# A change to a kernel

A Trainium2 kernel in raw Bass. Each change is traced through the code before it is run; then its result is given, and at the end why.

## The inputs

From the reference program:

~~~python
D_MODEL = 2048
BATCH = 1
SEQ = 256
DEPTH = 2
GRID_W = 64
D_MIX = D_MODEL
N_MIXERS = 4
D_GROUP = D_MIX // N_MIXERS
HEAD_DIM = 64
N_NA_HEADS = D_GROUP // HEAD_DIM
N_RET_HEADS = D_GROUP // HEAD_DIM
N_FFT_GROUPS = 4
FFT_GROUP_DIM = D_GROUP // N_FFT_GROUPS
NA_KH_MAX = 8
NA_KW = 16
RET_CHUNK = 128
CONV_WIDTH = 31
ROPE_BASE = 10000.0
EPS = 1e-6
N_IN_PIECES = 13
D_IN = N_IN_PIECES * D_GROUP
CTX_LEN = 256
N_MIXERS_2 = 2
N_POOL_LAYERS = (DEPTH + N_MIXERS_2 - 1) // N_MIXERS_2
N_MLA_LAYERS = DEPTH // N_MIXERS_2
POOL_WIDTH = D_MODEL
POOL_GROUPS = 4
POOL_GROUP_DIM = POOL_WIDTH // POOL_GROUPS
POOL_WINDOWS = (2, 4, 8, 16)
MLA_HEADS = 16
Q_LORA_RANK = 512
KV_LORA_RANK = 512
QK_NOPE_DIM = 128
QK_ROPE_DIM = 64
V_HEAD_DIM = 128
MLA_WIDTH = MLA_HEADS * V_HEAD_DIM
MLA_IN_WIDTH = Q_LORA_RANK + KV_LORA_RANK + QK_ROPE_DIM + MLA_WIDTH
MLA_SCALE = (QK_NOPE_DIM + QK_ROPE_DIM) ** -0.5
Q_BLOCK = 128
NORM_EPS = 1e-6
_drawn_inputs = setup_inputs
def setup_inputs(seed=0):
    out = dict(first_inputs(seed))
    for name, value in second_inputs(seed + 1).items():
        if name != "x":
            out[name + "_2"] = value
    return out
def setup_inputs(seed=0):
    import zlib
    import numpy as np
    out = dict(_drawn_inputs(seed))
    spreads = {}
    factors = {'norm_g': 8.0,
     'b_ada': 5.537,
     'na_rel_bias': 8.0,
     'conv_b': 8.0,
     'conv_ln_g': 8.0,
     'conv_ln_b': 8.0,
     'final_g': 29.602,
     'ada_b_2': 11.691,
     'pool_b_grp_2': 42.521,
     'mla_q_norm_2': 10.513,
     'post_norm_2': 3.232,
     'pool_scale_2': 4.172,
     'mla_kv_norm_2': 3.258}
    for name, (base, spread) in spreads.items():
        noise = np.random.default_rng([zlib.crc32(name.encode()), seed]).standard_normal(out[name].shape)
        drawn = base * np.exp(spread * noise) if base else spread * noise
        out[name] = __import__('jax').numpy.asarray(drawn.astype(out[name].dtype))
    for name, factor in factors.items():
        out[name] = (out[name] * factor).astype(out[name].dtype)
    return out
~~~

## The kernel

This version passes the check below. Parts that the changes do not touch are left out, as marked.

~~~python
import math
from contextlib import ExitStack
import numpy as np
import concourse.bass as bass
from concourse import mybir
F32 = mybir.dt.float32
F32R = mybir.dt.float32r
BF16 = mybir.dt.bfloat16
ALU = mybir.AluOpType
ACT = mybir.ActivationFunctionType
MUL, ADD, SUB, MAX = ALU.mult, ALU.add, ALU.subtract, ALU.max
D = 2048
KB = 1024
F_X, F_G, NA_Q, NA_K, NA_V, NA_G, R_Q, R_K, R_V, R_G, CV_A, CV_B, CV_G = range(13)
M_FFT, M_NA, M_RET, M_CV = range(4)
# ... lines 16 to 25 left out
    def t(key, l, col, n=4):
        return [(key, l, col + i * 128) for i in range(n)]
    def w(key, l, col, ks=range(4)):
# ... lines 29 to 57 left out
class Queue:
# ... lines 59 to 76 left out
    def emit(self, e):
        seen = {}
        for i, (fn, waits) in enumerate(self.ops):
# ... lines 80 to 92 left out
class Core:
    NRAW, NHI = 6, 3
    def __init__(self, nc, ctx, io):
        self.nc, self.ctx, self.io = nc, ctx, io
        sem = lambda n: ctx.enter_context(nc.semaphore(n))
        self.T, self.A, self.V, self.P, self.S = (Queue(sem("q_" + n)) for n in ("pe", "act", "dve", "pool", "sp"))
        self.slots = {}
        self.views = {}
        self.mem = {}
        self.bank = {b: [] for b in range(8)}
# ... lines 103 to 113 left out
        end = self.o_ms + 2048
# ... lines 115 to 120 left out
        self.hi = [self.sb(self.o_hi + i * 8 * KB, [128, 2048], F32R) for i in range(self.NHI)]
        self.act_r = self.sb(self.o_a, [128, 2, 2, 16, 256], F32R)
        self.act_f = self.sb(self.o_a, [128, 2, 2, 16, 256])
        self.t_act = [[None] * 16, [None] * 16]
# ... lines 125 to 133 left out
        self.row = self.sb(self.o_ms, [128, 512])
        self.ps = [ctx.enter_context(nc.psum_tensor(f"ps{i}", [128, 512], F32)) for i in range(8)]
        self.ident = self.cst[:, C_ID:C_ID + 128]
        self.ones = self.cst[:, C_ONE:C_ONE + 128]
        self.xs = nc.dram_tensor("xs", [128, 4096], F32).ap()
        self.ys = nc.dram_tensor("ys", [3, 128, 2048], F32).ap()
        self.units, self.jobs, self.lanes, self.later = [], {}, [], []
        self.t_row = self.t_spill = self.t_tab_used = None
        self.keys, self.nkey, self.nada = plan(), 0, 0
    def sb(self, off, shape, dtype=F32):
        base, end = next(r for r in self.regions if r[0] <= off < r[1])
        if (base, dtype) not in self.views:
            width = (end - base) // (2 if dtype == BF16 else 4)
            self.views[base, dtype] = self.nc.alloc_sbuf_tensor_at(f"m{len(self.views)}", [128, width], dtype, offset=16512 + base)
        size, n = 2 if dtype == BF16 else 4, math.prod(shape[1:])
        a = (off - base) // size
        assert off + n * size <= end
        v = self.views[base, dtype][:, a:a + n]
        names = [f"d{i}" for i in range(len(shape) - 1)]
        return v.rearrange(f"p ({' '.join(names)}) -> p {' '.join(names)}", **dict(zip(names, shape[1:]))) if len(names) > 1 else v
    def Z(self, i):
        return self.o_z + i * 4 * KB
    def O(self, i):
        return self.o_a + 32 * KB + i * 4 * KB
    def take(self, *names):
        w = []
        for n in names:
            assert self.mem.get(n, []) is not None, n
            w += self.mem.get(n, [])
            self.mem[n] = None
        return w
    def give(self, tokens, *names):
        for n in names:
            self.mem[n] = list(tokens)
# ... lines 168 to 171 left out
    def col(self, i, n=1):
        return self.wc[:, i:i + n]
    def vcol(self, name, i, n=1):
        return self.vec[:, VEC[name] + i:VEC[name] + i + n]
    def half(self, b, h):
        return self.ps[b][:, h * 256:h * 256 + 256]
    def dma(self, dst, src, slot, *w):
        if slot not in self.slots:
            self.slots[slot] = Slot(self.ctx.enter_context(self.nc.semaphore("d_" + slot)))
# ... lines 181 to 186 left out
    def act(self, dst, src, f, *w, **kw):
        want = self.TABLES.get(f, self.table)
        if want != self.table:
            self.table = want
            self.A.add(lambda e: e.preload_act_table_set(want), ())
        return self.A.add(lambda e: e.activation(dst, src, f, **kw), w)
    def copy(self, dst, src, *w, **kw):
        return self.act(dst, src, ACT.Copy, *w, **kw)
    def tt(self, dst, a, b, op, *w, q=None):
        return (q or self.V).add(lambda e: e.tensor_tensor(dst, a, b, op), w)
# ... lines 197 to 204 left out
    def stt(self, dst, a, s, b, op0, op1, *w):
        return self.V.add(lambda e: e.scalar_tensor_tensor(out=dst, in0=a, scalar=s, in1=b, op0=op0, op1=op1), w)
# ... lines 207 to 210 left out
    def mm(self, dst, l, r, start, stop, *w):
        return self.T.add(lambda e: e.matmul(dst, l, r, start=start, stop=stop), w)
    def tr(self, dst, src, *w):
        return self.T.add(lambda e: e.transpose(dst, src, self.ident), w)
    def mm3(self, dst, wh, wl, ah, al, start, stop, moving, *w):
        if moving:
            self.mm(dst, wh, ah, start, False, *w)
            self.mm(dst, wh, al, False, False)
            return self.mm(dst, wl, ah, False, stop)
        self.mm(dst, ah, wh, start, False, *w)
        self.mm(dst, al, wh, False, False)
        return self.mm(dst, ah, wl, False, stop)
    def split(self, hi, lo, src, *w):
        t = self.copy(hi, src, *w)
        return self.tt(lo, src, hi.bitcast(F32), SUB, t)
# ... lines 226 to 237 stand in the diff
            src = self.io["wm"][self.nkey]
            self.nkey += 1
        u = Unit(src, width, pe, post, ticks)
        self.units.append(u)
        return u
    def pe_tn(self, b, off, n, rhs, toks, free, done):
# ... lines 244 to 303 left out
    def ada_batch(self, whats, pairs, done=None, interleave=False):
        order = [(w, i) for i in range(16) for w in whats] if interleave else [(w, i) for w in whats for i in range(16)]
        jobs = []
        for w, i in order:
            fin = (lambda w=w: done(w)) if done and i == 15 else None
            jobs.append(Ada(self.io["wa"][self.nada], w, i, pairs, fin))
            self.nada += 1
        return jobs
    def spread(self, jobs, first, last):
        n = last - first + 1
        for i, a in enumerate(jobs):
            self.jobs.setdefault(first + i * n // len(jobs), []).append(a)
# ... lines 316 to 324 left out
        a.tok = t
# ... lines 326 to 355 left out
        state.update(high=0, low=0, ada=0)
# ... lines 357 to 406 left out
        self.src, self.width, self.pe, self.post, self.ticks, self.boundary = src, width, pe, post, ticks, None
class Ada:
    def __init__(self, src, what, i, pairs, done):
        self.src, self.width, self.what, self.i, self.pairs, self.done = src, 2048, what, i, pairs, done
class Mod:
    def __init__(self, k, bias, l, norm, post=None):
        self.k, self.bias, self.norm = k, VEC[bias] + l * 48, VEC[norm] + l * 16
# ... lines 414 to 416 left out
    def col(self, what, i):
        return self.k.col(self.at[what] + i)
# ... lines 419 to 428 left out
def log_sigmoid(k):
    x = k.vcol("logits", 0, 32)
    k.lg = k.cols(32)
    tmp = k.sb(k.o_ms, [128, 5, 32])
# ... lines 433 to 440 left out
    t = k.ts(p, u2, 1.0 / 19, 1.0 / 17, MUL, ADD, t)
# ... lines 442 to 444 left out
    t = k.tt(p, p, u, MUL, t)
    t = k.V.add(lambda e: e.tensor_scalar_min(a, x, 0.0), [t])
    k.t_lg = k.stt(k.col(k.lg, 32), p, -2.0, a, MUL, ADD, t)
class Layer:
# ... lines 449 to 455 stand in the diff
    def h_rhs(self, s, kt):
        return self.k.act_r[:, 0, s, kt, :]
    def h_lhs(self, s, kt, blk):
        return self.k.act_r[:, 0, s, kt, blk * 128:blk * 128 + 128]
    def h_tok(self, kt):
        return self.k.t_act[0][kt]
    def o_rhs(self, s, kt):
        return self.k.act_r[:, 1, s, kt, :]
# ... lines 464 to 469 left out
    def build(self):
        k, l = self.k, self.l
        self.begin = len(k.units)
# ... lines 473 to 493 left out
        if l:
            self.values("r_v", R_V, "O7", k.O(7))
        self.piece("na_g", NA_G, "Z3", k.Z(3), ACT.Silu)
        self.s = [k.sb(k.Z(1), [128, 4, 256], F32R), k.sb(k.Z(0), [128, 4, 256], F32R)]
        self.piece("r_g", R_G, "Z3", k.Z(3), ACT.Silu)
        self.pointwise()
        last = self.piece("cv_g", CV_G, "O3", k.O(3), ACT.Silu)
        post = last.post
        def h_done():
            post()
# ... lines 504 to 510 stand in the diff
        self.out_narrow()
        self.end = len(k.units) - 1
        k.lanes.append([self.begin - 4 if l else 3, self.fetch_positions(), None])
        k.lanes.append([side, self.side(), None])
        k.lanes.append([conv, self.conv(), None])
        k.lanes.append([side, self.gates(), None])
        k.lanes.append([len(k.units) - 15, self.fetch_x(), None])
# ... lines 518 to 521 left out
    def first_pieces(self):
        k, tok = self.k, self.tok
        bb = {NA_V: (0, 1), F_X: (2, 3), R_V: (4, 5)}
# ... lines 525 to 553 left out
        self.have[name] = []
# ... lines 555 to 558 left out
    def values(self, name, p, mem, off):
        k, bb = self.k, self.next_banks(2)
        for kq in range(4):
            u = k.unit(("win", self.l, kq, p * 512),
                       k.pe_kf(bb, self.h_lhs, self.h_tok, kq * 4, kq == 0, kq == 3, lambda blk, t: self.tok.__setitem__((p, blk), t)))
        u.post = lambda: self.evict_values(name, p, bb, mem, off)
    def wide_t(self, name, p, mem, off):
        k, bb = self.k, self.next_banks(4)
# ... lines 567 to 577 left out
    def piece(self, name, p, mem, off, f=ACT.Copy, nbs=range(4), **kw):
        k = self.k
        for nb in nbs:
# ... lines 581 to 584 left out
            if nb % 2:
                def post(b=b, nb=nb):
                    w = k.take(mem) if nb == 1 else []
                    if nb == 1:
                        self.have[name] = []
                    t = k.act(k.sb(off, [128, 2, 512])[:, nb // 2, :], k.ps[b][:, :], f, self.tok[p, nb], w, **kw)
                    k.bank[b] = [t]
# ... lines 592 to 604 stand in the diff
        tok = {}
# ... lines 606 to 614 stand in the diff
        k, bb = self.k, self.next_banks(2)
        tok = {}
        def post():
            w = k.take("Z2")
            f = k.sb(k.Z(2), [128, 2, 512])
            self.have["pw"] = []
            for i in range(2):
                t = k.copy(f[:, i, :], k.ps[bb[i]][:, :], tok[2 * i + 1], w)
                k.bank[bb[i]] = [t]
# ... lines 624 to 627 left out
    def conv(self):
        k, l = self.k, self.l
        a, g = k.sb(k.Z(0), [128, 4, 256]), k.sb(k.Z(3), [128, 4, 256])
        yield from self.wait_for("cv_b")
# ... lines 632 to 636 left out
        acc = a
# ... lines 638 to 640 left out
        for j in range(31):
            for c in range(4):
# ... lines 643 to 648 left out
                else:
                    p = prod[j % 3]
                    ta = k.copy(p[:, :], src, tu, pads, tp.get(j - 3), scale=wv)
                    t[c] = tp[j] = k.tt(acc[:, c, :], acc[:, c, :], p[:, :], ADD, ta, t[c], q=k.P)
            yield
        b = 6
        k.give([t[2], t[3]], "Z2")
        sq = k.sb(k.Z(1), [128, 4, 256])
        yield from self.bank_free(b)
        yield 1
        for c in range(4):
            tm = k.mm(k.half(b, 0), k.ones, acc[:, c, :], c == 0, c == 3, t[c], k.bank[b] if c == 0 else None)
# ... lines 661 to 667 stand in the diff
        yield 0
        w = k.take("Z2")
        r = k.sb(k.Z(2), [128, 256])
        tr, tl = k.rstd(r[:, :], k.half(b, 1), 1.0 / 512, tm, w)
        k.bank[b] = [tl]
        self.bank_busy[b] = False
        tn = k.tt(acc[:, :, :], acc[:, :, :], bc(r[:, :]), MUL, tr, tq)
        k.give([tn], "Z2")
# ... lines 676 to 688 left out
    def fourier(self):
        k = self.k
        x, cs = k.sb(k.Z(8), [128, 2, 512]), k.sb(k.Z(9), [128, 2, 512])
        f = k.sb(k.Z(4), [128, 4, 512])
        yield from self.wait_for("f_x")
# ... lines 694 to 708 left out
        for pair in range(2):
# ... lines 710 to 715 left out
            hi, lo = (self.y[s][:, 2 * pair:2 * pair + 2, :].rearrange("p a b -> p (a b)") for s in range(2))
# ... lines 717 to 721 left out
    def attention(self):
        k, l = self.k, self.l
        yield from self.wait_for("na_q", "na_k", "na_v")
        qT, kT, v = k.sb(k.O(2), [128, 4, 256]), k.sb(k.O(6), [128, 4, 256]), k.sb(k.O(3), [128, 2, 512])
        bias = [k.sb(k.Z(9) + i * 1536, [128, 384]) for i in range(2)]
# ... lines 727 to 732 left out
        t_bias, t_s, t_max, t_exp, t_tr, t_pt, t_pv, t_ob, t_turn = ({} for _ in range(9))
# ... lines 734 to 740 left out
        done = []
        for n in range(14):
# ... lines 743 to 752 left out
            if n % 2 and 0 <= p - 1 < 4:
                t = k.copy(o[:, p - 1, :], k.half(7, 1), t_turn[p - 1], w_o, t_ob.get(p))
                k.bank[7] = k.bank[7] + [t]
                done.append(t)
            h = n - 1
            if 0 <= h < 8:
                s, pp, c, cs = k.ps[4 + h % 2], pr[h % 2], c_max(h), c_sum(h // 2) + h % 2
                for i in range(2):
                    t_max[h] = k.ttr(pp[:, i, :], s[:, i * 256:i * 256 + 256], bias[h % 2][:, i * 128:i * 128 + 256], -3.0e38, ADD, MAX,
# ... lines 762 to 772 stand in the diff
                for i in range(2):
                    t_s[h] = k.mm(k.half(4 + h % 2, i), qT[r, j, (1 - i) * 128:(2 - i) * 128], kT[r, j, :], True, True,
                                  self.have["na_q"], self.have["na_k"], k.bank[4 + h % 2])
            h = n - 3
            if 0 <= h < 8:
                for i in range(2):
                    for kb in range(2):
                        t_pv[h] = k.mm(k.ps[7][:, i * 128 + h % 2 * 64:i * 128 + h % 2 * 64 + 64], pt[h % 2][:, kb, (1 - i) * 128:(2 - i) * 128],
                                       v[:, kb, h * 64:h * 64 + 64], kb == 0, kb == 1, t_pt[h], self.have["na_v"], k.bank[7])
# ... lines 782 to 799 left out
    def retention(self):
        k, l = self.k, self.l
        yield from self.wait_for("r_q", "r_k", "r_v")
        rq, rk, tmp, v = k.sb(k.Z(5), [128, 4, 256]), k.sb(k.Z(6), [128, 4, 256]), k.sb(k.Z(7), [128, 4, 256]), k.sb(k.O(7), [128, 2, 512])
# ... lines 804 to 806 left out
        o, sq, rr = k.sb(k.O(6), [128, 2, 512]), k.sb(k.O(2), [128, 2, 512]), k.sb(k.Z(7), [128, 2, 512])
        t_ex = k.dma(ex[:, :], k.io["tab"][:, T_EXP:T_EXP + 768], "m1", k.take("Z4"))
        w_tmp, w_dm, w_sd, w_o, w_sq = k.take("Z7"), k.take("Z9"), k.take("Z8"), k.take("O6"), k.take("O2")
# ... lines 810 to 813 left out
        for name, r in (("r_q", rq), ("r_k", rk)):
# ... lines 815 to 818 left out
            t1 = []
# ... lines 820 to 823 left out
            t2 = k.tt(r[:, :, :], r[:, :, :], bc(cos, 4), MUL, t, self.have[name], k.t_tab, q=k.P)
# ... lines 825 to 827 left out
        def decay(h):
            d = dm[h % 2]
            lf, lb = k.col(k.lg + l * 16 + h), k.col(k.lg + l * 16 + 8 + h)
            w = [t_ex, k.t_lg, t_sd[h - 2] if h > 1 else w_dm]
            a = k.act(d[:, 128:384], ex[:, 128:384], ACT.Exp, w, scale=lf)
            c = k.act(d[:, 0:128], ex[:, 384:512], ACT.Exp, w, scale=lb)
            c = k.act(d[:, 384:512], ex[:, 512:640], ACT.Exp, w, scale=lb)
            t_d[h] = k.tt(d[:, 128:256], d[:, 128:256], d[:, 384:512], MUL, a, c, q=k.P)
        decay(0)
        decay(1)
        t_raw, t_sq = [], []
        for n in range(5):
            if n:
                for h in (2 * n - 2, 2 * n - 1):
                    x = dm[h % 2]
                    d = bass.AP(x.tensor, x.offset, [x.ap[0], [128, 2], [1, 256]])
# ... lines 844 to 852 stand in the diff
                        r, j = slice(h % 2 * 64, h % 2 * 64 + 64), h // 2
                        t_s[h] = k.mm(k.half(4 + h % 2, i), rk[r, j, (1 - i) * 128:(2 - i) * 128], rq[r, j, :], True, True, t_rot, k.bank[4 + h % 2])
            if n:
                for h in (2 * n - 2, 2 * n - 1):
                    r, j = slice(h % 2 * 64, h % 2 * 64 + 64), h // 2
                    for i in range(2):
                        t_o[h] = k.mm(k.ps[7][r, j % 2 * 256:j % 2 * 256 + 256], v[:, 1 - i, h * 64:h * 64 + 64], sd[h % 2][:, i, :],
                                      i == 0, i == 1, t_sd[h], self.have["r_v"], k.bank[7] if h % 4 < 2 else None)
# ... lines 861 to 874 left out
        for i in range(2):
            t1, tl = k.rstd(rr[:, i, :], k.ps[4 + i][:, :], 1.0 / 64, tm[i], t_rot)
            k.bank[4 + i] = [tl]
            self.have["o_r"].append(k.tt(o[:, i, :], o[:, i, :], rr[:, i, :], MUL, t1, t_raw[i]))
        k.give(self.have["o_r"], "Z7")
        k.give(tm, "O2")
    def side(self):
        yield from self.fourier()
        yield from self.attention()
        yield from self.retention()
# ... lines 885 to 900 stand in the diff
            yield
        src = k.io["x"] if self.l == 0 else k.xs
        self.t_x = [k.dma(k.sb(k.Z(c), [128, 1024])[:, :], src[:, c * 1024:c * 1024 + 1024], f"x{c}", k.take(f"Z{c}"), k.t_spill) for c in range(4)]
        self.w_sq = k.take("Z4", "Z5")
    def residual(self, nb, y, w):
# ... lines 906 to 930 stand in the diff
        def post():
# ... lines 932 to 939 stand in the diff
        u.post = post
    def out_narrow(self):
        k, tok = self.k, self.tok
        for nb in range(4, 16):
            b = (4, 5, 0, 1, 2, 3)[nb // 2 - 2]
            u = k.unit(("wout_t", self.l, nb * 128),
                       k.pe_tn(b, nb % 2 * 256, 256, self.o_rhs, self.o_tok, nb % 2 == 0, lambda t, nb=nb: tok.__setitem__(("out", nb), t)))
            if nb % 2:
                def post(b=b, nb=nb):
# ... lines 949 to 955 stand in the diff
def x_flat(k, c):
    return k.sb(k.Z(c), [128, 1024])[:, :]
def dram_chunk(x, c):
    return x[:, c * 1024:c * 1024 + 1024]
def start(k, mod):
    t_x = [k.dma(x_flat(k, c), dram_chunk(k.io["x"], c), f"x{c}", k.take(f"Z{c}")) for c in range(4)]
    k.t_cst = k.dma(k.cst[:, :], k.io["cst"], "cst")
    t = k.dma(k.crow[0][:, :], k.io["crows"][0:1, :].to_broadcast([128, D]), "row0")
# ... lines 964 to 968 left out
    for c in range(4):
        q = k.sb(k.Z(4 + c), [128, 4, 256])
        tq = k.act(q[:, :, :], x_chunk(k, c)[:, :, :], ACT.Square, t_x[c], w)
        for i in range(4):
            t = k.mm(k.half(7, 0), k.ones, q[:, i, :], c == 0 and i == 0, c == 3 and i == 3, tq, k.t_cst)
    k.give([t], "Z4", "Z5", "Z6", "Z7")
    t_r, tl = k.rstd(k.row[:, 0:256], k.half(7, 0), 1.0 / D, t, k.t_lg)
    k.bank[7] = [tl]
    k.take("h")
# ... lines 978 to 984 stand in the diff
    for j in range(16):
        jobs[2 * j].done = None
# ... lines 987 to 1000 stand in the diff
        k.t_spill.append(t)
        k.give([t, k.t_row], f"Z{c}")
# ... lines 1003 to 1037 stand in the diff
    t2 = k.stt(rb, k.half(6, 1), 1.0 / D, rb, MUL, MUL, t2, tl)
# ... lines 1039 to 1046 stand in the diff
        k.t_row = k.tt(x, x, ra.unsqueeze(1).to_broadcast([128, 4, 256]), MUL, th)
        k.t_spill.append(k.dma(dram_chunk(k.xs, c), x_flat(k, c), f"xs{c}", k.t_row))
        k.give([k.t_spill[c]], f"Z{c}")
    k.give(t + [k.t_row], "Z4", "Z5")
class PoolLayer:
    def __init__(self, k, lat, ctx):
        self.k, self.lat, self.ctx = k, lat, ctx
        self.tok, self.t_u, self.t_p, self.t_grp, self.t_sg, self.t_y, self.t_win = {}, {}, {}, {}, {}, {}, {}
# ... lines 1055 to 1058 left out
        self.pl = k.sb(k.Z(2), [128, 4, 2, 256], F32R)
        self.plf = k.sb(k.Z(2), [128, 4, 2, 256])
        self.sg = k.sb(k.Z(4), [128, 4, 512])
        self.y2 = k.sb(k.Z(0), [128, 2, 16, 256])
        self.sq = [k.sb(k.Z(8) + i * 2 * KB, [128, 512]) for i in range(2)]
        self.acc = k.sb(k.Z(9), [128, 512])
# ... lines 1065 to 1077 left out
    def wide(self, key, post):
        k, bb = self.k, self.next_banks(4)
# ... lines 1080 to 1088 left out
        for nb in blocks:
# ... lines 1090 to 1092 left out
    def build(self):
        k = self.k
        self.begin = len(k.units)
        for g in range(4):
# ... lines 1097 to 1102 left out
            bb = self.next_banks(4)
# ... lines 1104 to 1110 left out
        self.end = len(k.units) - 1
# ... lines 1112 to 1118 left out
        k.bank[b] = [self.t_u[g, nb]]
# ... lines 1120 to 1124 left out
        k.bank[b] = [self.t_sg[g, nb]]
# ... lines 1126 to 1154 left out
    def evict_p(self, g, bb):
# ... lines 1156 to 1158 left out
        for nb in range(4):
            sg = self.sg[:, nb, :]
            if g < 3:
                dst, y, gate = sg, k.ps[bb[nb]][:, :], sg
            else:
                dst, y, gate = k.act_f[:, :, 1, 12 + nb, :], k.ps[bb[nb]][:, :].rearrange("p (h t) -> p h t", h=2), sg.rearrange("p (h t) -> p h t", h=2)
# ... lines 1165 to 1174 left out
    def halves(self, kt, t):
        k = self.k
        f, hi, lo, s = k.act_f[:, :, 1, kt, :], k.act_r[:, :, 0, kt, :], k.act_r[:, :, 1, kt, :], k.vcol("pool_scale_2", kt)
        t = k.copy(hi, f, t, self.w_y, scale=s)
        k.t_act[0][kt] = k.t_act[1][kt] = k.stt(lo, f, s, hi.bitcast(F32), MUL, SUB, t)
    def reload(self):
        k = self.k
        k.t_act[0], k.t_act[1] = [None] * 16, [None] * 16
# ... lines 1183 to 1191 left out
    def evict_o(self, nb, b, tok):
# ... lines 1193 to 1200 left out
        elif nb < 15:
            self.t_acc = self.t_sq[nb % 2] = k.tt(self.acc[:, :], self.acc[:, :], q[:, :], ADD, t, self.t_acc, q=k.P)
        else:
            self.t_sq15 = t
        for h, m in enumerate((self.ctx, self.lat)):
            self.t_y2[h, nb] = k.copy(self.y2[:, h, nb, :], k.half(b, h), tok, self.w_y2, m.t["gate"], scale=m.col("gate", nb))
        k.bank[b] = [self.t_y2[1, nb]]
def pool_to_mla(k, p, lat, ctx):
    x_in = [k.sb(k.o_row + i * 4 * KB, [128, 4, 256]) for i in range(2)]
# ... lines 1210 to 1216 stand in the diff
        t_in[i] = k.dma(x_in_flat[i % 2][:, :], dram_chunk(k.xs if h else k.io["ctx"], c), f"xi{i % 2}",
                        t_used[i - 2] if i > 1 else st["row0"], k.t_spill[c] if h else None)
    def begin():
        st["row0"] = k.take("row0")
        fetch(0)
# ... lines 1222 to 1237 stand in the diff
        r = k.sb(k.Z(9) + 2 * KB + h * KB, [128, 256])
        t_r, tl = k.rstd(r[:, :], k.half(b, 0), 1.0 / D, t)
        k.bank[b] = [tl]
        return r[:, :], t_r, tl
    def boundary():
        b, = p.next_banks(1)
        k.mm(k.ps[b][:, :], k.ones, p.acc[:, :], True, False, p.t_acc, k.bank[b])
        t = k.mm(k.ps[b][:, :], k.ones, p.sq[1][:, :], False, True, p.t_sq15)
        st["row"], tl = k.rstd(k.row[:, :], k.ps[b][:, :], 1.0 / D, t, k.t_row)
        k.bank[b] = [tl]
# ... lines 1248 to 1274 stand in the diff
    def __init__(self, k, lat):
        self.k, self.lat = k, lat
        self.tok, self.bank_n = {}, 0
        o, flat = k.o_a, lambda off: k.sb(off, [128, 4, 256])
        self.gT = k.sb(k.Z(4), [128, 16, 256])
# ... lines 1280 to 1282 left out
        self.sq = {256: flat(k.o_row), 512: k.sb(k.o_row, [128, 4, 512])}
        self.kr = k.sb(k.o_j, [128, 512])
        self.tmp = k.sb(k.o_j + 2 * KB, [128, 2, 256])
# ... lines 1286 to 1291 left out
        self.y2 = k.sb(k.Z(0), [128, 16, 256])
# ... lines 1293 to 1316 left out
    def build(self):
        k = self.k
        self.begin = len(k.units)
        def gate(first, dst, y, t):
# ... lines 1321 to 1323 left out
        bb = self.banks(4)
# ... lines 1325 to 1338 left out
        two = lambda x, nb: x[:, nb - 1:nb + 1, :].rearrange("p a b -> p (a b)")
# ... lines 1340 to 1361 left out
        for nb in range(4):
# ... lines 1363 to 1377 left out
        for nb in range(4, 16):
# ... lines 1379 to 1383 left out
        self.end = len(k.units) - 1
# ... lines 1385 to 1387 left out
        b, row = 7, k.row[:, 0:n]
# ... lines 1389 to 1391 left out
        t_r, tl = k.rstd(row, k.ps[b][:, 0:n], 1.0 / 512, t, k.t_row)
        k.bank[b] = [tl]
# ... lines 1394 to 1399 left out
        t1 = k.copy(self.kr[:, :], k.ps[b][:, :], self.tok["kr",], k.t_junk)
        k.bank[b] = [t1]
# ... lines 1402 to 1416 left out
        before = lambda d: [d[4 * g - 5]] if g > 1 else []
        bq = self.banks(2)
        places = lambda bb: [(bb[0], 0), (bb[0], 256), (bb[1], 0), (bb[1], 256)]
        two = lambda x, i: x[:, 2 * i:2 * i + 2, :].rearrange("p a b -> p (a b)")
# ... lines 1421 to 1436 left out
        def values(blk, t):
            self.t_v[g, blk] = k.copy(self.v[g % 2][:, blk, :], k.ps[bk[blk]][:, :], t, self.w_h, before(self.t_o))
            k.bank[bk[blk]] = [self.t_v[g, blk]]
            self.tok["v", g, blk] = t
# ... lines 1441 to 1463 left out
        st = k.cols(20)
        t_max, t_exp, t_tr, t_pt, t_ob, t_turn = ({} for _ in range(6))
# ... lines 1466 to 1531 left out
        k.t_row = t_turn[15]
    def evict_o(self, nb, y, b, last):
# ... lines 1534 to 1538 left out
        acc = k.sb(k.Z(9) + 2 * KB, [128, 256])
# ... lines 1540 to 1549 left out
        k.bank[b] = [self.t_y2[nb]]
    def finish(self):
        k = self.k
        acc, sq = k.sb(k.Z(9) + 2 * KB, [128, 256]), k.sb(k.Z(9) + KB, [128, 256])
        k.mm(k.half(6, 0), k.ones, acc[:, :], True, False, self.t_acc, k.bank[6])
        t = k.mm(k.half(6, 0), k.ones, sq[:, :], False, True, self.t_sq15)
        t_r, _ = k.rstd(k.row[:, 0:256], k.half(6, 0), 1.0 / D, t, k.t_row)
        done = []
# ... lines 1558 to 1563 left out
def program(nc, io):
    ctx = ExitStack()
    with ctx:
        k = Core(nc, ctx, io)
        k.na_st = k.cols(16)
        l0m, l1m = Mod(k, "b_ada", 0, "norm_g"), Mod(k, "b_ada", 1, "norm_g")
        pl, pc, ml, mc = (Mod(k, "ada_b_2", i, "pre_norm_2", "post_norm_2") for i in (0, 0, 1, 1))
        start(k, l0m)
        l0 = Layer(k, 0, l0m)
        l1 = Layer(k, 1, l1m)
        pool = PoolLayer(k, pl, pc)
        mla = MlaLayer(k, ml)
        def done(*mods):
            def f(what):
                w = k.V.last()
                for m in mods:
                    m.finish(what)
                return w
            return f
        def change_row(i, which, w):
# ... lines 1584 to 1589 left out
            k.lanes.append([0, load(), None])
        def gate1(what):
            change_row(0, 2, done(l1m)(what))
        def mla_ss(what):
            w = done(ml, mc)(what)
            if what == "gs":
                k.give([w], "row0")
# ... lines 1597 to 1606 stand in the diff
        def end0():
            layer_to_layer(k, l0, l1)
            change_row(1, 1, None)
        k.units[l0.end].boundary = end0
        k.units[l1.end].boundary = lambda: layer_to_pool(k, l1, pl)
        k.lanes.append([l1.begin + 54, context_h(k, pc), None])
# ... lines 1613 to 1619 left out
        def _(e):
            k.T.emit(e)
        @b.scalar
        def _(e):
            k.A.emit(e)
        @b.vector
        def _(e):
            k.V.emit(e)
        @b.gpsimd
        def _(e):
            k.P.emit(e)
        @b.sync
        def _(e):
# ... lines 1633 to 1661 left out
    tok = np.arange(256)
# ... lines 1663 to 1682 left out
    col = lambda a: a.reshape(-1, 128).T
# ... lines 1684 to 1699 left out
    bias = x["na_rel_bias"][:, :, dr + 7, dc]
    bias = np.where(inside, bias, np.float32(-1e30)).transpose(0, 2, 1, 3, 4).reshape(2, 128, 8 * 384)
# ... lines 1702 to 1736 left out
def kernel(**inputs):
# ... lines 1738 to 1741 left out
    io = {n[3:]: nc.dram_tensor(n, a.shape, F32, kind="ExternalInput").ap() for n, a in host.items()}
    io["out"] = nc.dram_tensor("out_0_dram", (128, 4096), F32, kind="ExternalOutput").ap()
# ... lines 1744 to 1746 left out
~~~

## The check

Each version is built for the chip and then run in the instruction-level simulator with its race detector on. The run must end, and the outputs must be finite and agree with the reference within bounds. A version can fail by a data race, a semaphore race, a deadlock, NaN or inf, wrong values, a read of memory that it has not written, or a refusal by the build. The simulator fills memory that was never written with NaN and refuses most reads of bytes that still belong to an earlier tile.

## Change 1, to the kernel above

~~~diff
--- before.py
+++ after.py
@@ -226,12 +226,24 @@
     def rstd(self, dst, src, scale, *w):
         t = self.act(dst, src, ACT.Ln, *w, scale=scale, bias=self.cst[:, C_EPS:C_EPS + 1])
         return self.act(dst, dst, ACT.Exp, t, scale=-0.5), t
-    def form_h(self, h, kt, src, m, rs, *w):
-        lo_f, lo, hi = self.act_f[:, h, 1, kt, :], self.act_r[:, h, 1, kt, :], self.act_r[:, h, 0, kt, :]
-        t1 = self.stt(lo_f, src, m.col("gs", kt), rs, MUL, MUL, *w)
-        t2 = self.act(hi, lo_f, ACT.Identity, t1, bias=m.col("shift", kt), scale=1.0)
-        self.t_act[h][kt] = self.stt(lo, lo_f, m.col("shift", kt), hi.bitcast(F32), ADD, SUB, t2)
-        return t1
+    def h_scale(self, h, kt, src, m, rs, *w):
+        return self.stt(self.act_f[:, h, 1, kt, :], src, m.col("gs", kt), rs, MUL, MUL, *w)
+    def h_high(self, h, kt, m, t):
+        return self.act(self.act_r[:, h, 0, kt, :], self.act_f[:, h, 1, kt, :], ACT.Identity, t, bias=m.col("shift", kt), scale=1.0)
+    def h_low(self, h, kt, m, t):
+        lo = self.stt(self.act_r[:, h, 1, kt, :], self.act_f[:, h, 1, kt, :], m.col("shift", kt), self.act_r[:, h, 0, kt, :].bitcast(F32),
+                      ADD, SUB, t)
+        self.t_act[h][kt] = lo
+    def form_h(self, h, src, m, rs, *w):
+        t1, t2 = {}, {}
+        for n in range(18):
+            if n < 16:
+                x, t = src(n)
+                t1[n] = self.h_scale(h, n, x, m, rs, t, *w)
+                t2[n] = self.h_high(h, n, m, t1[n])
+            if n >= 2:
+                self.h_low(h, n - 2, m, t2[n - 2])
+        return t1[15]
     def unit(self, key, pe, post=None, src=None, width=2048, ticks=None):
         if key is not None:
             assert self.keys[self.nkey] == key, (self.keys[self.nkey], key)
@@ -449,7 +461,7 @@
     def __init__(self, k, l, mod):
         self.k, self.l, self.mod = k, l, mod
         self.tok, self.have, self.bank_busy = {}, {}, {6: False}
-        self.x, self.acc, self.sq_read = [None] * 16, {}, {}
+        self.x, self.acc, self.sq_read, self.n_sq = [None] * 16, {}, {}, 0
         k_ = k
         self.X4 = lambda nb: k_.sb(k_.Z(nb // 4), [128, 4, 256])[:, nb % 4, :]
         self.build()
@@ -504,7 +516,7 @@
             k.give([self.tok[CV_G, 3]], "h")
             w = k.take("O7")
             f, g = k.sb(k.Z(2), [128, 2, 512]), k.sb(k.O(3), [128, 2, 512])
-            t = [self.o_out(M_CV, i, f[:, i, :], g[:, i, :], self.have["pw"], self.have["cv_g"], w) for i in range(2)]
+            t = self.o_out(M_CV, [f[:, i, :] for i in range(2)], [g[:, i, :] for i in range(2)], self.have["pw"], self.have["cv_g"], w)
             k.give(t, "Z2")
         last.post = h_done
         self.out_wide()
@@ -592,13 +604,19 @@
                     self.have[name].append(t)
                 u.post = post
         return u
-    def o_out(self, m, pair, src, gate, *w):
-        k = self.k
-        f = k.sb(k.O(4 + m), [128, 2, 512])[:, pair, :]
-        kt = 4 * m + 2 * pair
-        hi, lo = (k.act_r[:, 1, s, kt:kt + 2, :].rearrange("p a b -> p (a b)") for s in range(2))
-        t1 = k.tt(f, src, gate, MUL, *w)
-        k.t_act[1][kt] = k.t_act[1][kt + 1] = k.split(hi, lo, f, t1)
+    def o_out(self, m, src, gate, *w):
+        k = self.k
+        f = k.sb(k.O(4 + m), [128, 2, 512])
+        t1 = [k.tt(f[:, i, :], src[i], gate[i], MUL, *w) for i in range(2)]
+        halves = [[k.act_r[:, 1, s, 4 * m + 2 * i:4 * m + 2 * i + 2, :].rearrange("p a b -> p (a b)") for s in range(2)] for i in range(2)]
+        def split():
+            yield 1
+            t2 = [k.copy(halves[i][0], f[:, i, :], t1[i]) for i in range(2)]
+            yield 0
+            for i in range(2):
+                t = k.tt(halves[i][1], f[:, i, :], halves[i][0].bitcast(F32), SUB, t2[i])
+                k.t_act[1][4 * m + 2 * i] = k.t_act[1][4 * m + 2 * i + 1] = t
+        k.lanes.append([0, split(), None])
         return t1
     def small(self, key, m, src, toks, gate, gate_off, mems):
         k, bb = self.k, self.next_banks(2)
@@ -606,9 +624,9 @@
         def post():
             w = k.take(f"O{4 + m}")
             g = k.sb(gate_off, [128, 2, 512])
-            for pair in range(2):
-                t = self.o_out(m, pair, k.ps[bb[pair]][:, :], g[:, pair, :], tok[2 * pair + 1], self.have[gate], w)
-                k.bank[bb[pair]] = [t]
+            t = self.o_out(m, [k.ps[b][:, :] for b in bb], [g[:, i, :] for i in range(2)], tok[1], tok[3], self.have[gate], w)
+            for i in range(2):
+                k.bank[bb[i]] = [t[i]]
             k.give([tok[3]], *mems)
         k.unit(key, k.pe_t4([(bb[0], 0), (bb[0], 256), (bb[1], 0), (bb[1], 256)], 256, lambda s, kt: src[s][:, kt, :], toks, tok.__setitem__), post)
     def pointwise(self):
@@ -661,7 +679,9 @@
         yield 0
         bc = lambda x: x.unsqueeze(1).to_broadcast([128, 4, 256])
         td = k.stt(acc[:, :, :], bc(k.half(b, 0)), -1.0 / 512, acc[:, :, :], MUL, ADD, tm)
+        yield 1
         tq = k.act(sq[:, :, :], acc[:, :, :], ACT.Square, td, t)
+        yield 0
         yield 1
         for c in range(4):
             tm = k.mm(k.half(b, 1), k.ones, sq[:, c, :], c == 0, c == 3, tq, td)
@@ -762,11 +782,12 @@
                                      k.col(c + i), t_bias[h], t_s[h], t_tr.get(h - 2), w_pr)
                 k.bank[4 + h % 2] = [t_max[h]]
                 tn = k.smul(k.col(c + 2, 2), k.col(c, 2), -1.0, t_max[h], t_exp.get(h - 2))
-                for i in range(2):
-                    t_exp[h] = k.act(pp[:, i, :], pp[:, i, :], ACT.Exp, tn, t_ob.get(h // 2 - 2), bias=k.col(c + 2 + i), accum_out=k.col(cs + 2 * i))
                 if h + 2 < 8:
                     load(h + 2)
             yield 1
+            if 0 <= h < 8:
+                for i in range(2):
+                    t_exp[h] = k.act(pp[:, i, :], pp[:, i, :], ACT.Exp, tn, t_ob.get(h // 2 - 2), bias=k.col(c + 2 + i), accum_out=k.col(cs + 2 * i))
             h = n
             if h < 8:
                 r, j = slice(h % 2 * 64, h % 2 * 64 + 64), h // 2
@@ -844,9 +865,10 @@
                     t_sd[h] = k.tt(sd[h % 2][:, :, :], k.ps[4 + h % 2][:, :].rearrange("p (a b) -> p a b", a=2), d, MUL,
                                    t_s[h], t_d[h], t_o.get(h - 2), w_sd)
                     k.bank[4 + h % 2] = [t_sd[h]]
-                    if h + 2 < 8:
-                        decay(h + 2)
             yield 1
+            for h in (2 * n, 2 * n + 1):
+                if 0 < n < 4:
+                    decay(h)
             if n < 4:
                 for i in range(2):
                     for h in (2 * n, 2 * n + 1):
@@ -885,16 +907,13 @@
     def gates(self):
         k = self.k
         g = k.sb(k.Z(3), [128, 2, 512])
+        two = lambda x: [x[:, i, :] for i in range(2)]
         yield from self.wait_for("o_na", "na_g")
-        o = k.sb(k.O(1), [128, 2, 512])
-        w = k.take("O5")
-        t = [self.o_out(M_NA, i, o[:, i, :], g[:, i, :], self.have["o_na"], self.have["na_g"], w) for i in range(2)]
-        k.give(t, "Z3")
+        yield 0
+        k.give(self.o_out(M_NA, two(k.sb(k.O(1), [128, 2, 512])), two(g), self.have["o_na"], self.have["na_g"], k.take("O5")), "Z3")
         yield from self.wait_for("o_r", "r_g")
-        o = k.sb(k.O(6), [128, 2, 512])
-        w = k.take("O2")
-        t = [self.o_out(M_RET, i, o[:, i, :], g[:, i, :], self.have["o_r"], self.have["r_g"], w) for i in range(2)]
-        k.give(t, "Z3")
+        yield 0
+        k.give(self.o_out(M_RET, two(k.sb(k.O(6), [128, 2, 512])), two(g), self.have["o_r"], self.have["r_g"], k.take("O2")), "Z3")
     def fetch_x(self):
         k = self.k
         while k.mem.get("Z3") is None or k.mem.get("Z0") is None:
@@ -906,25 +925,44 @@
         k = self.k
         x = self.X4(nb)
         self.x[nb] = k.stt(x, y, self.mod.col("gate", nb), x, MUL, ADD, w, self.t_x[nb // 4], self.mod.t["gate"])
+    def square(self, nb, w):
+        k = self.k
+        i = self.n_sq % 3
+        self.n_sq += 1
+        sq = k.sb(k.Z(4) + i * 2 * KB, [128, 512])
+        t = k.act(sq, k.sb(k.Z(nb // 4), [128, 2, 512])[:, nb % 4 // 2, :], ACT.Square, w, self.sq_read.get(i), self.w_sq)
+        return i, sq, t
+    def scale_x(self, nb, w):
+        for n in (nb, nb + 1):
+            self.x[n] = self.k.copy(self.X4(n), self.X4(n), w, self.x[n], scale=self.k.vcol("final_g", n))
     def squares(self, nb):
-        k = self.k
-        xx = k.sb(k.Z(nb // 4), [128, 2, 512])[:, nb % 4 // 2, :]
-        sq = k.sb(k.Z(4) + nb // 2 % 2 * 2 * KB, [128, 512])
-        def total(n, w):
-            acc = k.sb(k.Z(5) + n * KB, [128, 256])
-            t = k.act(sq[:, :], xx, ACT.Square, w, self.sq_read.get(nb // 2 % 2), self.w_sq)
+        k, done = self.k, []
+        yield 1
+        for n in range(1 + self.l):
+            done.append(self.square(nb, [self.x[nb], self.x[nb + 1]]))
+            if n < self.l:
+                self.scale_x(nb, done[0][2])
+        yield 0
+        for n, (i, sq, t) in enumerate(done):
+            acc = self.acc_at(n)
             if n not in self.acc:
-                ta = k.tt(acc[:, :], sq[:, 0:256], sq[:, 256:512], ADD, t, self.w_sq, q=k.P)
+                ta = k.tt(acc, sq[:, 0:256], sq[:, 256:512], ADD, t, self.w_sq, q=k.P)
             else:
-                ta = k.tt(acc[:, :], acc[:, :], sq[:, 0:256], ADD, t, self.acc[n], q=k.P)
-                ta = k.tt(acc[:, :], acc[:, :], sq[:, 256:512], ADD, ta, q=k.P)
-            self.acc[n] = self.sq_read[nb // 2 % 2] = ta
-            return t
-        t = total(0, [self.x[nb], self.x[nb + 1]])
-        if self.l == 1:
-            for i in range(2):
-                self.x[nb + i] = k.copy(self.X4(nb + i), self.X4(nb + i), t, self.x[nb + i], scale=k.vcol("final_g", nb + i))
-            total(1, [self.x[nb], self.x[nb + 1]])
+                ta = k.tt(acc, acc, sq[:, 0:256], ADD, t, self.acc[n], q=k.P)
+                ta = k.tt(acc, acc, sq[:, 256:512], ADD, ta, q=k.P)
+            self.acc[n] = self.sq_read[i] = ta
+    def acc_at(self, n):
+        return self.k.sb(self.k.Z(5) + 2 * KB + n * KB, [128, 256])
+    def sum_squares(self, b):
+        k, tok = self.k, []
+        for n in range(1 + self.l):
+            i, sq, t = self.square(14, [self.x[14], self.x[15]])
+            if n < self.l:
+                self.scale_x(14, t)
+            k.mm(k.half(b, n), k.ones, self.acc_at(n), True, False, self.acc[n], k.bank[b])
+            k.mm(k.half(b, n), k.ones, sq[:, 0:256], False, False, t)
+            tok.append(k.mm(k.half(b, n), k.ones, sq[:, 256:512], False, True))
+        return tok
     def out_wide(self):
         k, tok = self.k, self.tok
         banks = self.next_banks(4)
@@ -932,8 +970,8 @@
             for nb in range(4):
                 self.residual(nb, k.half(banks[nb], 0), tok["out", nb])
                 k.bank[banks[nb]] = [self.x[nb]]
-            self.squares(0)
-            self.squares(2)
+            for nb in (0, 2):
+                k.lanes.append([0, self.squares(nb), None])
         for n, m in enumerate((M_NA, M_FFT, M_CV, M_RET)):
             u = k.unit(("wout", self.l, m, 0),
                        k.pe_tw(banks, 256, self.o_rhs, self.o_tok, m * 4, n == 0, n == 3, lambda nb, t: tok.__setitem__(("out", nb), t)))
@@ -949,7 +987,8 @@
                     for n in (nb - 1, nb):
                         self.residual(n, k.half(b, n % 2), tok["out", nb])
                     k.bank[b] = [self.x[nb]]
-                    self.squares(nb - 1)
+                    if nb < 15:
+                        k.lanes.append([0, self.squares(nb - 1), None])
                 u.post = post
 def x_chunk(k, c):
     return k.sb(k.Z(c), [128, 4, 256])
@@ -978,7 +1017,8 @@
     def tile(j):
         mod.finish("shift", j, j + 1)
         mod.finish("gs", j, j + 1)
-        k.t_row = k.form_h(0, j, x_chunk(k, j // 4)[:, j % 4, :], mod, k.row[:, 0:256], mod.t["shift"], mod.t["gs"], t_r, t_x[j // 4])
+        k.t_row = k.h_scale(0, j, x_chunk(k, j // 4)[:, j % 4, :], mod, k.row[:, 0:256], mod.t["shift"], mod.t["gs"], t_r, t_x[j // 4])
+        k.h_low(0, j, mod, k.h_high(0, j, mod, k.t_row))
         if j % 4 == 3:
             k.give([k.t_row], f"Z{j // 4}")
     jobs = k.ada_batch(["shift", "gs"], [(0, mod)], interleave=True)
@@ -987,14 +1027,12 @@
         jobs[2 * j + 1].done = lambda j=j: tile(j)
         k.jobs[j] = jobs[2 * j:2 * j + 2]
 def layer_to_layer(k, a, b):
-    acc = k.sb(k.Z(5), [128, 256])
-    t = k.mm(k.half(6, 0), k.ones, acc[:, :], True, True, a.acc[0], k.bank[6])
-    k.give([t], "Z4", "Z5")
+    t = a.sum_squares(6)
+    k.give(t, "Z4", "Z5")
     t_r, tl = k.rstd(k.row[:, 0:256], k.half(6, 0), 1.0 / D, t, k.t_row)
     k.bank[6] = [tl]
     w = k.take("h")
-    for kt in range(16):
-        k.t_row = k.form_h(0, kt, a.X4(kt), b.mod, k.row[:, 0:256], t_r, a.x[kt], b.mod.t["shift"], b.mod.t["gs"], w)
+    k.t_row = k.form_h(0, lambda kt: (a.X4(kt), a.x[kt]), b.mod, k.row[:, 0:256], t_r, b.mod.t["shift"], b.mod.t["gs"], w)
     k.t_spill = []
     for c in range(4):
         t = k.dma(dram_chunk(k.xs, c), x_flat(k, c), f"xs{c}", a.x[4 * c:4 * c + 4])
@@ -1003,35 +1041,52 @@
     k.give([a.tok["out", 15]], *[f"O{i}" for i in range(8)])
     k.t_act[1] = [None] * 16
 def context_h(k, mod):
-    while any(k.mem.get(n) is None for n in ("h", "Z6", "Z7", "Z8", "Z9")) or None in (mod.t["gs"], mod.t["shift"]):
+    while any(k.mem.get(n) is None for n in ("h", "Z6", "Z7", "Z8", "Z9")):
         yield
     w = k.take("h")
     t_c = [k.dma(x_flat(k, 6 + c), dram_chunk(k.io["ctx"], c), f"c{c}", k.take(f"Z{6 + c}")) for c in range(4)]
     k.t_act[0] = [None] * 16
-    yield
-    yield
+    for _ in range(4):
+        yield
     tmp = [k.act_f[:, 0, 1, 8 + 4 * i:12 + 4 * i, :] for i in range(2)]
     t = None
     for c in range(4):
+        yield 1
         ta = k.act(tmp[1 if c else 0], x_chunk(k, 6 + c)[:, :, :], ACT.Square, t_c[c], w, t if c > 1 else None)
+        yield 0
         t = k.tt(tmp[0], tmp[0], tmp[1], ADD, ta, t, q=k.P) if c else ta
-        yield
     t = k.tt(tmp[0][:, 0:2, :], tmp[0][:, 0:2, :], tmp[0][:, 2:4, :], ADD, t, q=k.P)
     t = k.tt(tmp[0][:, 0, :], tmp[0][:, 0, :], tmp[0][:, 1, :], ADD, t, q=k.P)
-    yield
+    yield 1
+    yield 0
+    yield 1
     t = k.mm(k.half(7, 0), k.ones, tmp[0][:, 0, :], True, True, t, k.bank[7])
-    yield
-    r = k.sb(k.Z(5) + 2 * KB, [128, 256])
-    t_r, tl = k.rstd(r[:, :], k.half(7, 0), 1.0 / D, t)
+    yield 0
+    r = k.row[:, 256:512]
+    t_r, tl = k.rstd(r, k.half(7, 0), 1.0 / D, t, k.t_row)
     k.bank[7] = [tl]
-    for kt in range(16):
-        t = k.form_h(0, kt, x_chunk(k, 6 + kt // 4)[:, kt % 4, :], mod, r[:, :], t_r, mod.t["shift"], mod.t["gs"], w, tl)
-        if kt % 4 == 3:
-            k.give([t], f"Z{6 + kt // 4}")
-            yield
+    while None in (mod.t["gs"], mod.t["shift"]):
+        yield
+    def free(c, t):
+        k.t_row = t
+        k.give([t], f"Z{6 + c}")
+    yield from spread_h(k, 0, lambda kt: x_chunk(k, 6 + kt // 4)[:, kt % 4, :], mod, r, free, t_r, mod.t["shift"], mod.t["gs"], w, tl)
+def spread_h(k, h, src, mod, r, free, *w):
+    t1, t2 = {}, {}
+    for c in range(5):
+        yield 0
+        for kt in range(4 * c, 4 * c + 4):
+            if kt >= 4:
+                k.h_low(h, kt - 4, mod, t2[kt - 4])
+        if c < 4:
+            for kt in range(4 * c, 4 * c + 4):
+                t1[kt] = k.h_scale(h, kt, src(kt), mod, r, *w)
+            free(c, t1[kt])
+            yield 1
+            for kt in range(4 * c, 4 * c + 4):
+                t2[kt] = k.h_high(h, kt, mod, t1[kt])
 def layer_to_pool(k, a, mod):
-    s = [k.sb(k.Z(5) + i * KB, [128, 256]) for i in range(2)]
-    t = [k.mm(k.half(6, i), k.ones, s[i][:, :], True, True, a.acc[i], k.bank[6]) for i in range(2)]
+    t = a.sum_squares(6)
     ra, rb = k.row[:, 0:256], k.row[:, 256:512]
     t_r, tl = k.rstd(ra, k.half(6, 0), 1.0 / D, t, k.t_row)
     t2 = k.tt(rb, ra, ra, MUL, t_r)
@@ -1039,8 +1094,7 @@
     k.bank[6] = [t2]
     t2, _ = k.rstd(rb, rb, 1.0, t2)
     t2 = k.tt(rb, rb, ra, MUL, t2)
-    for kt in range(16):
-        th = k.form_h(1, kt, a.X4(kt), mod, rb, t2, a.x[kt], mod.t["shift"], mod.t["gs"], a.tok["out", 15])
+    th = k.form_h(1, lambda kt: (a.X4(kt), a.x[kt]), mod, rb, t2, mod.t["shift"], mod.t["gs"], a.tok["out", 15])
     k.t_spill = []
     for c in range(4):
         x = x_chunk(k, c)[:, :, :]
@@ -1210,7 +1264,7 @@
     x_in_flat = [k.sb(k.o_row + i * 4 * KB, [128, 1024]) for i in range(2)]
     tmp = [k.act_f[:, 0, 1, 8 + 4 * i:12 + 4 * i, :] for i in range(2)]
     src = [(1, c) for c in range(4)] + [(0, c) for c in range(4)]
-    t_in, t_used, t_tmp, t_x, st = {}, {}, {}, {}, {}
+    t_in, t_used, t_tmp, t_x, t_sq, st = {}, {}, {}, {}, {}, {}
     y = lambda h, c: p.y2[:, h, 4 * c:4 * c + 4, :]
     def fetch(i):
         h, c = src[i]
@@ -1222,16 +1276,19 @@
         fetch(1)
         yield
     k.lanes.append([p.end - 4, begin(), None])
-    def chunk(i, b):
+    def chunk_x(i):
         h, c = src[i]
         r = k.row[:, h * 256:h * 256 + 256].unsqueeze(1).to_broadcast([128, 4, 256])
         k.t_row = t = k.tt(y(h, c), y(h, c), r, MUL, st["row"], p.t_y2[h, 4 * c + 3])
-        t = t_x[h, c] = t_used[i] = k.tt(y(h, c), y(h, c), x_in[i % 2][:, :, :], ADD, t, t_in[i])
+        t_x[h, c] = t_used[i] = k.tt(y(h, c), y(h, c), x_in[i % 2][:, :, :], ADD, t, t_in[i])
         if i + 2 < 8:
             fetch(i + 2)
-        tq = k.act(tmp[i % 2], y(h, c), ACT.Square, t, t_tmp.get(i - 2), st["free"])
+    def chunk_square(i):
+        t_sq[i] = k.act(tmp[i % 2], y(*src[i]), ACT.Square, t_x[src[i]], t_tmp.get(i - 2), st["free"])
+    def chunk_sum(i, b):
+        c = src[i][1]
         for j in range(4):
-            t = k.mm(k.half(b, 0), k.ones, tmp[i % 2][:, j, :], c == 0 and j == 0, c == 3 and j == 3, tq, k.bank[b] if c == 0 and j == 0 else None)
+            t = k.mm(k.half(b, 0), k.ones, tmp[i % 2][:, j, :], c == 0 and j == 0, c == 3 and j == 3, t_sq[i], k.bank[b] if c == 0 and j == 0 else None)
         t_tmp[i] = t
         return t
     def norm(h, t, b):
@@ -1248,27 +1305,34 @@
         st["free"] = [p.tok["pout_t", 0, 15]]
         k.t_act[0], k.t_act[1] = [None] * 16, [None] * 16
         for i in range(4):
-            t = chunk(i, 6)
+            chunk_x(i)
+            chunk_square(i)
+            t = chunk_sum(i, 6)
         r, t_r, tl = norm(1, t, 6)
-        for kt in range(16):
-            t = k.form_h(1, kt, p.y2[:, 1, kt, :], lat, r, t_r, t_x[1, kt // 4], lat.t["shift"], lat.t["gs"], st["free"])
+        t = k.form_h(1, lambda kt: (p.y2[:, 1, kt, :], t_x[1, kt // 4]), lat, r, t_r, lat.t["shift"], lat.t["gs"], st["free"])
         k.t_spill = [k.dma(dram_chunk(k.xs, c), x_flat(k, 4 + c), f"xs{c}", t_x[1, c]) for c in range(4)]
         for c in range(4):
             k.give([k.t_spill[c], t], f"Z{4 + c}")
         k.lanes.append([p.end + 1, context(), None])
     def context():
         for i in range(4, 8):
-            t = chunk(i, 7)
-            yield
+            yield 0
+            chunk_x(i)
+            yield 1
+            chunk_square(i)
+            if i > 4:
+                t = chunk_sum(i - 1, 7)
+        yield 0
+        yield 1
+        t = chunk_sum(7, 7)
+        yield 0
         r, t_r, tl = norm(0, t, 7)
-        for kt in range(16):
-            t = k.form_h(0, kt, p.y2[:, 0, kt, :], ctx, r, t_r, t_x[0, kt // 4], ctx.t["shift"], ctx.t["gs"], st["free"], tl)
-            if kt % 4 == 3:
-                k.give([t], f"Z{kt // 4}")
-                if kt == 15:
-                    k.give([t_used[7]], "row0")
-                    k.give([t], "Z8", "Z9")
-                yield
+        def free(c, t):
+            k.give([t], f"Z{c}")
+            if c == 3:
+                k.give([t_used[7]], "row0")
+                k.give([t], "Z8", "Z9")
+        yield from spread_h(k, 0, lambda kt: p.y2[:, 0, kt, :], ctx, r, free, t_r, *t_x.values(), ctx.t["shift"], ctx.t["gs"], st["free"], tl)
     k.units[p.end].boundary = boundary
 class MlaLayer:
     SCALE = (128 + 64) ** -0.5
@@ -1597,10 +1661,10 @@
         def mla_gate(what):
             k.give([done(ml)(what)], "row1")
         k.mem["row0"] = k.mem["row1"] = None
-        k.spread(k.ada_batch(["gate"], [(0, l0m)], done(l0m)), 16, 30)
-        k.spread(k.ada_batch(["shift", "gs"], [(0, l1m)], done(l1m)), 31, l0.end - 4)
+        k.spread(k.ada_batch(["gate"], [(0, l0m)], done(l0m)), 16, 33)
+        k.spread(k.ada_batch(["shift", "gs"], [(0, l1m)], done(l1m)), 34, l0.end - 2)
         k.spread(k.ada_batch(["gate"], [(0, l1m)], gate1), l1.begin + 1, l1.begin + 14)
-        k.spread(k.ada_batch(["shift", "gs"], [(1, pl), (0, pc)], done(pl, pc)), l1.begin + 22, l1.begin + 56)
+        k.spread(k.ada_batch(["shift", "gs"], [(1, pl), (0, pc)], done(pl, pc)), l1.begin + 18, l1.begin + 62)
         k.spread(k.ada_batch(["gate"], [(1, pl), (0, pc)], done(pl, pc)), pool.begin + 1, pool.begin + 15)
         k.spread(k.ada_batch(["shift", "gs"], [(1, ml), (0, mc)], mla_ss), pool.begin + 16, pool.begin + 44)
         k.spread(k.ada_batch(["gate"], [(1, ml)], mla_gate), mla.begin + 1, mla.begin + 21)
~~~

### Trace

1. The hunks, in the diff's order.
 - `form_h` becomes `h_scale`, `h_high`, `h_low` and a loop of 18 trips; it touches `act_f`/`act_r` and `t_act`.
 - `Layer.__init__` gains `n_sq`.
 - `o_out` takes both pairs; its split goes to a lane that yields 1, then 0.
 - `small` and `h_done` follow the new signature.
 - `conv`, `attention` and `retention` move some activations after a `yield 1`.
 - `gates` yields 0 before each `o_out`.
 - `squares` becomes a generator with three 2 KB buffers at Z4; the accumulators move to Z5 + 2 KB; `sum_squares` finishes block 14 on PE.
 - `start`, `layer_to_layer`, `layer_to_pool`, `context_h`, `spread_h` and `pool_to_mla` follow.
 - Three `spread` ranges of Ada jobs move.

2. `form_h`, by hand. Trip 0 does scale 0 and high 0; trip 2 does scale 2, high 2, low 0; trip 15 does scale 15, high 15, low 13; trips 16 and 17 do low 14 and 15. Every kt is lowered once. `h_high` waits on t1[n], and `h_low` on t2[n], which itself follows t1[n]. Does `h_low` writing `act_r[:, h, 1, kt]` over `act_f` of the same bytes clash? It is elementwise in place, as before, and the ACT read of those bytes precedes it through t2. The return t1[15] is the last scale on V, so a wait on it covers all reads of `src` and `rs` by `h_scale`, since VectorE is strict FIFO and one queue counter counts completions. `h_low` reads neither. Closed.

3. Waits in `form_h`: `x, t = src(n)`, then `h_scale(..., t, *w)`. In `layer_to_layer` t is `a.x[kt]`, a token; `w` is a list, and lists were already passed. In `layer_to_layer`, `k.rstd(..., t, k.t_row)` now passes `t` as a list of tokens; `form_h` passes `t_r` among `w`. Legal by the same mixture as `a.x[4 * c:4 * c + 4]`, a list given to `dma`.

4. `o_out` lane. Who reads the split before it exists? `o_tok` reads `k.t_act[1][kt]` when the PE operation is emitted. The lane is `[0, split(), None]`, and units `wout` begin after `last.post`. `h_done` appends the CV lane at the post of `cv_g`'s last unit; the `wout` order is M_NA, M_FFT, M_CV, M_RET. M_CV is third, M_FFT and M_NA earlier. If the token were None when read, the assert in `o_tok` would stop the trace. `t_act[1]` was set to None by `layer_to_layer`, so a stale token would not cover it. The lane runner is in left-out lines 326 to 406, with `state.update(high=0, low=0, ada=0)`; pe functions are generators that fetch tokens. The passing code already produced M_NA and M_RET values from `gates`, a lane, which shows that PE units tolerate operands made in lanes at some pace.

5. `o_out` memory: f at O(4+m). For M_NA the f at O5, given by `take("O5")`; for RET at O6, whose src is O6 itself, and `take("O2")` orders it against sq at O2... With m = M_RET = 2, O(4+2) = O6, in place. `w` of O2 is taken as before. hi and lo halves, `act_r[:, 1, s, 4m..]`: o_a + 32 KB holds O0 to O7 of 4 KB each, and `act_r[:, 1, 0]` is 16 KB at o_a + 32 KB (index [1,0,...] = 1·2·16·256·4 = 32 KB). So hi of m lies in O(m), lo in O(4+m). Hi of M_FFT is O0, of M_NA O1, of M_RET O2, of M_CV O3.

6. Here lies a question: hi of M_NA overwrites O1, which is the `o` source of `gates`. Pair 0's hi is the first 2 KB of O1, read by t1[0]; the copy waits t1[i], and pair 1's hi is the second 2 KB read by t1[1]. hi index 4m+2i covers two kt of 1 KB, 2 KB: matching. For M_CV hi is O3, where gate g of `cv_g` sits, in the same halves; t1[i] reads g[i]. For RET hi at O2, whose wait `take("O2")` reaches t1 and through it the copy. For FFT, hi at O0: does `small`'s gate lie at O0? The copy waits on t1[i] which reads gate[i], so the same pattern. lo lies over f; the copy of f precedes through t2. Closed.

7. `small`: waits `tok[1], tok[3]` for both; pair i was written by tok 2i and 2i+1. t[i] frees bank i. The split does not read PSUM. Closed.

8. `conv`: the Square is emitted after `yield 1`, tq defined before its use. `t` there is the list of accumulation tokens, and `td` orders it. `yield 0; yield 1` follow. Closed. `bank_busy` is unchanged.

9. `attention`: the Exp moves after `load(h + 2)` and `yield 1`, under `h = n - 1`, still the value at that point; tn, pp, c, cs come from this trip's first block under the same guard. `load(h + 2)` refills bias[h % 2], not pp. Readers of t_exp[h]: `tn` of h + 2 uses `t_exp.get(h - 2)`, set two trips earlier. The transposes of h run at h = n - 2 or so, a later trip. `yield 1` may mean the high slot for ACT. In trip n the block before at lines 743 to 752 might use t_exp for n - 1 in the same trip; those lines are left out, but they come before the old Exp too. Closed.

10. `retention`: decay(h+2) for h in (2n-2, 2n-1) becomes decay(2n), decay(2n+1) for n = 1..3, that is 2..7. Same set. It uses t_sd[h - 2], set just above, and t_d is read the next trip. Closed.

11. `squares`: three buffers at Z4, 6 KB, so up to Z5 + 2 KB; accumulators at Z5 + 2 KB and + 3 KB end at Z6. No overlap. `sq_read.get(i)` is now the last Pool add reading slot i. For l = 1 each lane run uses two slots. Between the square at `yield 1` and the adds after `yield 0`, another squares lane may square: lane A takes slots 0 and 1, lane B takes 2 and 0. If B's square were emitted before A's adds, `sq_read[0]` would still be A's predecessor, and slot 0 would be overwritten while A's Pool add is not yet recorded. Does that happen? `out_wide` post appends two lanes, `squares(0)` and `squares(2)`, at the same moment.

12. With l = 1: lane 1 runs to the `yield 1` phase, squares slots 0, 1; then `yield 0`. If the runner advances all lanes per phase, lane 2 squares slots 2 and 0 in the same phase. Then slot 0 is written by B's second Square with `sq_read.get(0)` None, while A's add of slot 0 waits only on its own Square: two accesses with no order, and A's add may see B's data. For l = 0, two lanes use slots 0 and 1 safely. The runner that decides this is in left-out lines 326 to 406; whether it drains one lane's phase before the next cannot be seen. The figure of three slots suggests the author counted one pair in flight plus one.

13. `sum_squares`: the square(14) for n = 0, 1 waits `sq_read.get(i)`, and the acc tokens must exist: `self.acc[n]` from the last lane. If the lane of `squares(12)` has not finished, `acc` would miss it. The post of nb = 13 appends it, two units before the boundary, so it depends on ticks. Slots 3 distinct from the two used last. k.half(b, 0) and half(b, 1) groups in bank 6 run one after the other, so the second `start` clears bits only after the first group's sum is complete. `scale_x(14)` waits the first Square. Closed.

14. `context_h`: r moves from Z5 + 2 KB (now the accumulator) to `k.row[:, 256:512]`, with wait `k.t_row`; row spans 512 columns. `layer_to_pool` writes rb into the same columns; its rstd writes ra with `k.t_row`, while `rb` follows on V after t_r; `free` sets k.t_row to the last V scale. Closed. `spread_h`: trip 0 scales 0-3, high 0-3; trips 1-3 low and scale; trip 4 low 12-15. All 16.

15. `pool_to_mla`: tmp for chunk i waits `t_tmp.get(i - 2)`; chunk_sum(i - 1) is emitted after chunk_square(i), and square i + 1 needs t_tmp[i - 1], set by then. For i = 4 t_tmp[2] exists. `*t_x.values()` covers all eight. `h_high` shares act_f lo bytes with tmp (kt 8 to 15); `tl` follows the sums. Closed.

16. Weighing: most moves carry their tokens. The riskiest new access is the slot reuse of step 12, `sq = k.sb(k.Z(4) + i * 2 * KB, ...)`, closed only if lanes advance one at a time: the printed lane list with state `high`/`low` counters suggests lanes are taken in turn with budgets, and a lane that yields a kind is held until a slot of that kind. Nothing printed makes a failure certain; a pass is forecast with a data race as the leading alternative.

Verdict before the run: it passes the check (chance of passing: 60 in 100).

### Result

The version failed with a data race.

~~~text
RaceCondition: Single-core race (core 0)
WRITE(m25_74) without proper synchronization with prior op READ(m25_74) which is Pool instruction #104, but this WRITE is only synchronized with Pool instructions through #102.
Prior Instruction I-17776 :  PL TensorTensor wait:S[q_act]>=433 out=[dt.float32@m25_74_set+5632:[[10240, 128], [1, 256]]] in=[dt.float32@m25_74_set+4096:[[10240, 128], [1, 256]], dt.float32@m25_74_set+4352:[[10240, 128], [1, 256]]] op=AluOpType.add  update:S[q_pool]++1
Current Instruction I-13621 : ACT Activation wait:S[q_act]>=439 out=[dt.float32@m25_74_set+4096:[[10240, 128], [1, 512]]] in=[dt.float32@m25_74_set+512:[[10240, 128], [1, 512]], 0, 1, 0] func=ActivationFunctionType.Square  update:S[q_act]++1
~~~

## Trying a fix

Step 12 found it. Prior: layer 1's first Pool add of `squares`, out +5632, still reading slot 0 at +4096, waits q_act>=433. Current: squares(2)'s second Square, input +512, writes that slot after q_act>=439. Pool #104 was unrecorded. The add must be recorded before the lane yields.

~~~diff
--- before.py
+++ after.py
@@ -943,5 +943,4 @@
             if n < self.l:
                 self.scale_x(nb, done[0][2])
-        yield 0
         for n, (i, sq, t) in enumerate(done):
             acc = self.acc_at(n)
@@ -952,4 +951,5 @@
                 ta = k.tt(acc, acc, sq[:, 256:512], ADD, ta, q=k.P)
             self.acc[n] = self.sq_read[i] = ta
+        yield 0
     def acc_at(self, n):
         return self.k.sb(self.k.Z(5) + 2 * KB + n * KB, [128, 256])
~~~

Squares and adds of one lane now run with no yield between, so any later Square on a slot finds its last add in sq_read, whichever lane comes next. Every token exists when it is used, slots and space stay the same, and the yields keep their count and values. What remains is a second fault behind this one, likely in the unseen lane runner: a split or squares(12) lane unfinished when its result is needed. Chance of passing: 80 in 100.

The patched version passed the check.

The pass shows that moving `yield 0` behind the adds, which records `sq_read` and `acc` before another lane squares, gives the missing wait: a cure. The patched version was not run on a chip. It gives up only the separation of Squares and Pool adds by a yield. That the last squares lane finishes before `sum_squares` rests on the unseen lane runner; the run shows it only for this schedule.

## Why change 1 failed

The rule, from the code, is that a slot's reader must be recorded before its next writer is emitted. Before the change, `total` emitted the Square and its adds together and recorded the read at once. A chip is exposed too: the Trainium skill's architecture overview calls unsynchronised access by independent engines to one memory a real hazard. No run on a chip is shown, so wrong output there is not shown either.

The trace in hindsight. Steps 11 and 12 reached the exact fault. Step 16 then set it aside because lanes might "advance one at a time".

That was assumed. The printed `gates` waits by `yield from self.wait_for("o_r", "r_g")` for the `self.have["o_r"]` that `retention` fills in the lane of `side`, which suggests that a yield hands control to other lanes. The two lanes were appended together, and no token ties block 2's Square to block 0's adds.

Step 13 is also wrong in calling the final slots "distinct from the two used last". In layer 1, seven pairs use fourteen slots, so the final squares take slots 2 and 0, and the last pair used 0 and 1. Only the recorded `sq_read[0]` guards slot 0. Step 13 also closed although it had noted that `sum_squares` depends on the last lane having finished. The lines of `sum_squares` stand unchanged in the patched version.

To carry over. When a write and the recording of its reader are split across yields, run by hand two generators queued together over the rotating slots, and check that each reuse finds its reader already recorded.
